# A change to a kernel

A Trainium2 kernel in raw Bass. Each change is traced through the code before it is run; then its result is given, and at the end why.

## The inputs

From the reference program:

~~~python
D_MODEL = 1024
BATCH = 1
SEQ = 512
DEPTH = 2
GRID_W = 64
CTX_LEN = 256
FOUR_GROUPS = 4
FOUR_GC = D_MODEL // 8
FOUR_WIDTH = FOUR_GROUPS * FOUR_GC
NA_HEADS = 8
NA_HEAD_DIM = D_MODEL // 16
NA_WIDTH = NA_HEADS * NA_HEAD_DIM
NA_WIN_ROWS = 8
NA_WIN_COLS = 16
POOL_SIZES = (2, 4, 8, 16)
POOL_GC = D_MODEL // len(POOL_SIZES)
MLP_HIDDEN = 4 * D_MODEL
N_MOD = 6
RMS_EPS = 1e-6
N_EVEN = (DEPTH + 1) // 2
N_ODD = DEPTH // 2
DEPTH_2 = 1
ATTN_HEAD_DIM = 64
ATTN_Q_HEADS = 16
ATTN_KV_HEADS = 2
ATTN_GROUP = ATTN_Q_HEADS // ATTN_KV_HEADS
ATTN_WIDTH = ATTN_Q_HEADS * ATTN_HEAD_DIM
ATTN_KV_WIDTH = ATTN_KV_HEADS * ATTN_HEAD_DIM
WINDOW = 128
ATTN_BLOCK = 128
HGRN_EXPAND = 128
HGRN_HEADS = D_MODEL // HGRN_EXPAND
HGRN_K = HGRN_EXPAND
HGRN_V = D_MODEL // HGRN_HEADS
HGRN_KEY_WIDTH = HGRN_HEADS * HGRN_K
HGRN_WIDTH = HGRN_HEADS * HGRN_V
CHUNK = 64
FFN_HIDDEN = -(-(8 * D_MODEL) // (3 * 256)) * 256
EPS = 1e-6
NEG_INF = -1e30
IN_WIDTH = sum(IN_SPLITS)
def setup_inputs(seed=0):
    out = dict(first_inputs(seed))
    for name, value in second_inputs(seed + 1).items():
        if name != "x":
            out[name + "_2"] = value
    return out
def setup_inputs(seed=0):
    import zlib
    import numpy as np
    out = dict(_drawn_inputs(seed))
    spreads = {}
    factors = {'norm1_g': 5.946,
     'q_norm_g': 8.0,
     'k_norm_g': 8.0,
     'rpb': 8.0,
     'norm_mix_g_2': 4.952,
     'b_in_2': 8.0,
     'attn_sinks_2': 58.927,
     'hgrn_lb_logits_2': 8.0,
     'hgrn_norm_g_2': 8.0,
     'norm_ffn_g_2': 3.247}
    for name, (base, spread) in spreads.items():
        noise = np.random.default_rng([zlib.crc32(name.encode()), seed]).standard_normal(out[name].shape)
        drawn = base * np.exp(spread * noise) if base else spread * noise
        out[name] = __import__('jax').numpy.asarray(drawn.astype(out[name].dtype))
    for name, factor in factors.items():
        out[name] = (out[name] * factor).astype(out[name].dtype)
    return out
~~~

## The kernel

This version passes the check below. Parts that the changes do not touch are left out, as marked.

~~~python
from contextlib import ExitStack
import numpy as np
import concourse.bass as bass
from concourse import mybir
F32 = mybir.dt.float32
F32R = mybir.dt.float32r
ALU = mybir.AluOpType
ACT = mybir.ActivationFunctionType
AX_X = mybir.AxisListType.X
P = 128
D = 1024
KC = D // P
S = 512
L = 256
BC = 256
# ... lines 16 to 26 left out
RAW = 4
PLAN = [("v", 2), ("k", 2), ("q", 2), ("f", 2), ("wout", 4), ("mlp0", 32), ("pool", 4), ("mlp1", 32),
        ("aq", 4), ("akv", 1), ("ga", 8), ("hgrn", 16), ("gb", 8), ("wout2", 4), ("ffn", 34)]
FIRST, _at = {}, 0
for _name, _n in PLAN:
    FIRST[_name] = _at
# ... lines 33 to 40 left out
MOD_EARLY, MOD_MID = 6, 10
C_ID, C_ONH, C_ONE, C_EPS, C_EPSQ, C_ONV, C_SEL, C_END = 0, 128, 256, 257, 258, 259, 387, 389
# ... lines 43 to 45 left out
def build_program(nc, t):
    es = ExitStack()
    with es:
# ... lines 49 to 55 left out
        uh = at("uh", [P, KC, S], F32R, o); o += 16 * KB
        ul = at("ul", [P, KC, S], F32R, o); o += 16 * KB
        sqx = at("sqx", [P, KC, S], F32, 32 * KB)
        mmid0 = at("mmid0", [P, 4, 2 * BC], F32, 24 * KB)
        mmid1 = at("mmid1", [P, 4, 2 * BC], F32, 40 * KB)
        raw = at("raw", [P, RAW, KC, BC], F32, o); o += 32 * KB
        wh = at("wh", [P, 2, KC, BC], F32R, o); o += 16 * KB
        wl = at("wl", [P, 2, KC, BC], F32R, o); o += 16 * KB
# ... lines 64 to 75 left out
        rc = at("rc", [P, 2, 4], F32, o); o += 32
        modf = at("modf", [P, 8, KC, BC], F32, A)
# ... lines 78 to 88 left out
        mraw = at("mraw", [P, 2, 4, 2 * BC], F32, A + 48 * KB)
# ... lines 90 to 107 left out
        acc = at("acc", [P, 2, 2 * BC], F32, A + 88 * KB)
# ... lines 109 to 118 left out
        zt = at("zt", [P, FG, 4, BC], F32, A + 16 * KB)
# ... lines 120 to 155 left out
        bank = [nc.alloc_psum_tensor(f"bank{i}", [P, S], F32) for i in range(8)]
        raw_full = [sem(f"raw_full{i}") for i in range(RAW)]
        split_hi, split_lo = sem("split_hi"), sem("split_lo")
# ... lines 159 to 211 left out
        ones_h = con[:, C_ONH:C_ONH + P]
        ones_v = con[:, C_ONV:C_ONV + P]
        sel = con[:, C_SEL:C_SEL + 2]
        one_col = con[:, C_ONE:C_ONE + 1]
        eps_col = con[:, C_EPS:C_EPS + 1]
        epsq_col = con[:, C_EPSQ:C_EPSQ + 1]
        def f32(x):
# ... lines 219 to 230 stand in the diff
            eng.wait_ge(bank_full[bank_of(b, 1)], used(b, q, per) + 1)
        HN = [("k", 0), ("k", 1), ("kc", 0), ("k", 2), ("k", 3), ("q", 0), ("q", 1), ("q", 2), ("q", 3), ("kc", 1)]
        HN_AFTER = {(3, -1): 0, (3, 0): 1, (3, 1): 2, (4, 0): 3, (4, 1): 4, (5, 0): 5, (5, 1): 6, (6, 0): 7, (6, 1): 8, (7, 0): 9}
        def hn_place(i):
            kind, m = HN[i]
            if kind == "kc":
                return bank[4 + m][:, :], ctx_free, kcT[:, 2 * m:2 * m + 2, :].rearrange("p a n -> p (a n)")
# ... lines 238 to 263 left out
        def mod_bank(p):
            return bank[0] if MOD_EARLY <= 2 * p < MOD_MID else bank[7]
        def mod_part(m):
            if MOD_EARLY <= m < MOD_MID:
# ... lines 268 to 296 left out
        def is_head(n):
            return 0 <= n < HG_HEADS
        PAIRS = [(hp, w) for hp in range(4) for w in range(QT)]
        def by_column(x, lo, n):
            return x.rearrange("p (r c) -> p r c", c=COLS)[:, :, lo:lo + n]
        block = es.enter_context(nc.Block())
        @block.sync
# ... lines 304 to 311 stand in the diff
                    sp.wait_ge(mod0_full, 8)
                else:
                    mod_summed(sp, m - 2, q, per)
                if m == MOD_EARLY:
                    wait_block(sp, 7)
                sp.dma_start(mod_part(m), t["w_modr"][count(m, q, per)]).then_inc(mraw_full[m % 2], 16)
            sp.dma_start(craw[:], t["c_cols"]).then_inc(c_in, 16)
# ... lines 319 to 332 left out
            for b in range(8):
                if 4 <= b + 2 <= 8:
                    load(b + 2, t["w_in"][b + 2] if b < 6 else t["w_out"][0])
                if 2 * b < MOD_EARLY:
# ... lines 337 to 346 left out
                if b == 5:
# ... lines 348 to 350 left out
                    mod_summed(sp, MOD_EARLY - 1)
# ... lines 352 to 356 left out
            for m in range(MOD_EARLY, MOD_MID):
# ... lines 358 to 366 left out
            with sp.Fori(0, 4) as q:
                for j in range(8):
                    if j == 4:
                        sp.wait_ge(ccol_full, 1)
                    load(m0 + j, (t["w1_0"] if j < 4 else t["w2_0"])[4 * q + j % 4], q, 8)
                    if j >= 2:
                        load_mod(MOD0 + j - 2, q, 6)
# ... lines 374 to 380 stand in the diff
            with sp.Fori(0, 4) as q:
                for j in range(8):
                    load(b0 + j, (t["w1_1"] if j < 4 else t["w2_1"])[4 * q + j % 4], q, 8)
            b0 = FIRST["aq"]
            for j in range(5):
                load(b0 + j, t["w_att2"][j])
                if j == 3:
# ... lines 388 to 408 left out
            for j in range(10):
                load(b0 + 24 + j, t["w_gu"][16 + j] if j < 6 else t["w_dn"][8 + j - 6, :, 0:6, :], nk=KC if j < 6 else 6)
            for k in range(KC):
                sp.wait_ge(out_ready, k + 1)
                sp.dma_start(t["out"][:, k, :], fin[:, k, :]).then_inc(out_done, 16)
            sp.wait_ge(out_done, 16 * KC)
        @block.scalar
        def _(act):
            def split(b, q=0, per=0, part=None):
# ... lines 418 to 435 stand in the diff
                    h_wait(act, name, k)
                    if k >= 2:
                        act.wait_ge(sq_added, added(name) + max(k - 2, 1))
                    elif i:
                        act.wait_ge(sum_full, i)
                    act.activation(sq[:, k % 2, 0:n], src[:, k, :], ACT.Square).then_inc(sq_ready, 1)
            def plain_highs(name, ks):
# ... lines 443 to 452 left out
            def root(name, n=S):
                i = NORM[name]
                act.wait_ge(sum_full, i + 1)
                out, c = (rrow[:, 0, :], P) if name not in ("x", "ctx") else (rc[:, 0, 0:n // P], n // P)
                act.activation(out, norm_banks(name)[0][:, 0:c], ACT.Sqrt, bias=eps_col, scale=P / D).then_inc(root_ready, 1)
            def highs(name, shift, hi, n=S, beside=None, between=None):
                i = NORM[name]
                for k in range(KC):
                    if beside is not None and k in (2, 3):
                        split(beside, part=k - 2)
                    if between is not None and k == 6:
                        between()
                    if name in EARLY and k in (4, 5):
                        split(THIRD[name], part=k - 4)
                    act.wait_ge(t_ready, 8 * i + k + 1)
                    if shift is None:
                        ins = act.activation(hi[:, k, :], tt[:, k % 2, 0:n], ACT.Copy)
# ... lines 470 to 478 left out
            split(0)
            root("x")
            def rows_out(u):
                act.wait_ge(rows_full, u + 1)
                act.activation(modrow[:, u % 2, :], bank[4 + u % 2][:, 0:2 * P], ACT.Copy).then_inc(rows_copied, 1)
# ... lines 484 to 488 left out
            for k in range(KC):
                act.wait_ge(t_ready, k + 1)
                act.activation(uh[:, k, :], tt[:, k % 2, :], ACT.Identity, bias=mx[:, k, 0, 0:1]).then_inc(uhi_ready, 1)
                if k == 3:
                    split(1)
# ... lines 494 to 506 left out
            def hn_root(i):
# ... lines 508 to 510 left out
                if HN[i][0] == "q":
                    act.activation(tt[:, i % 2], bank[6][:], ACT.Sqrt, bias=epsq_col, scale=float(DH)).then_inc(hroot_ready, 1)
                else:
                    act.activation(tt[:, i % 2], bank[6][:], ACT.Sqrt, bias=eps_col).then_inc(hroot_ready, 1)
            for b in range(8):
                if b:
                    split(b + 1)
                if b in (1, 2):
                    act.wait_ge(ctx_full, b)
                    act.activation(vc[:, :, BC * (b - 1):BC * b], bank[3 + b][:].rearrange("p (a n) -> p a n", a=2), ACT.Copy).then_inc(ctx_free, 1)
# ... lines 521 to 523 left out
                for half in range(2):
# ... lines 525 to 531 left out
                    if b < 2:
                        act.wait_ge(bank_full[bi], used(b) + 1)
                        act.activation(vnat[:, 2 * half:2 * half + 2, BC * b:BC * b + BC],
                                       bank[bi][:].rearrange("p (a n) -> p a n", a=2), ACT.Copy).then_inc(bank_free[bi], 1)
                    if b >= 6:
# ... lines 537 to 539 left out
                        act.activation(fT[:, 2 * (b - 6) + half, :], bank[bi][:], ACT.Copy).then_inc(bank_free[bi], 1)
            def y_copy(g):
# ... lines 542 to 544 left out
                act.activation(ysb[:, g % 2], bank[6 + g % 2][:].rearrange("p (a n) -> p a n", a=4), ACT.Copy).then_inc(y_ready, 1)
            y_copy(0)
            for g in range(FG):
# ... lines 548 to 550 left out
                act.activation(uh[:, g, :], bank[4 + g % 2][:], ACT.Copy).then_inc(four_hi, 1)
# ... lines 552 to 557 left out
            def copy_pt(i):
                if i >= 2:
                    act.wait_ge(o_full, i - 1)
                for e in range(2):
                    act.wait_ge(pt_full, 2 * i + e + 1)
                    act.activation(pT[:, i % 2, e, :], bank[6 + e][:], ACT.Copy).then_inc(pt_copied, 1)
            def o_high(hp):
# ... lines 565 to 567 left out
                act.activation(uh[:, 4 + hp, :].rearrange("p (r w c) -> p w r c", r=ROWS, c=QC),
                               bank[2 + hp % 2][:].rearrange("p (w r c) -> p w r c", r=ROWS, c=QC), ACT.Copy).then_inc(o_hi, 1)
# ... lines 570 to 577 left out
            for b in range(8, 12):
                split(b + 1)
# ... lines 580 to 582 left out
            split(FIRST["mlp0"] + 1)
            statistics("mlp0", (7,))
            root("mlp0")
            def mlp(layer, after):
                b0 = FIRST[f"mlp{layer}"]
                def group(q, last=False, first=False):
                    for j in range(8):
                        for half in range(2 if j < 4 else 0):
                            bi, m = bank_of(b0 + j, half), 2 * j + half
                            if first and j == 0:
# ... lines 593 to 600 left out
                        if (not last or j < 7) and not (first and j == 0):
                            split(b0 + j + 2, q, 8)
                        if last and j >= 4:
                            if j < 7 or after not in EARLY:
                                statistics(after, (2 * (j - 4), 2 * (j - 4) + 1))
                            else:
                                statistics(after, (6,))
                                split(b0 + 33)
                                statistics(after, (7,))
                if layer == 0:
                    group(0, first=True)
                with act.Fori(1 - layer, 3) as q:
                    group(q)
                group(3, True)
# ... lines 615 to 620 stand in the diff
            def pool_out(g):
                for half in range(2):
# ... lines 623 to 629 stand in the diff
            for k in range(KC):
                h_wait(act, "mlp1", k)
                act.wait_ge(sum_full, NORM["mlp1"]) if k < 2 else act.wait_ge(sq_summed, k - 1)
                act.activation(sq[:, k % 2], h[:, k, :], ACT.Square).then_inc(sq_ready, 1)
            root("mlp1")
            highs("mlp1", lambda k: mod(1, 3, k), uh)
            mlp(1, "mix2")
            highs("mix2", None, uh)
# ... lines 638 to 640 left out
            for j in range(5):
# ... lines 642 to 650 left out
                if j:
                    split(b0 + j + 2)
# ... lines 653 to 661 left out
            def copy_pt2(i):
# ... lines 663 to 666 left out
                act.activation(pT2[:, i % 2].rearrange("p (e n) -> p e n", e=2)[:, :, 0:w], bank[6][:].rearrange("p (e n) -> p e n", e=2)[:, :, 0:w], ACT.Copy).then_inc(pt2_copied, 1)
            def o2_high(c):
                act.wait_ge(o2_full, 4 * c + 4)
                act.activation(ah[:, c, :], bank[c % 2][:], ACT.Copy).then_inc(o2_hi, 1)
            for i in range(len(ITEMS2) + 3):
# ... lines 672 to 677 left out
                if i >= 8 and i % 8 in (2, 3) and i < len(ITEMS2):
                    split(FIRST["ga"] + 1 + i // 8, part=i % 8 - 2)
            o2_high(KC - 1)
            split(FIRST["ga"] + 5)
            for j in range(4):
# ... lines 683 to 686 left out
                if j < 3:
                    split(FIRST["ga"] + 6 + j)
# ... lines 689 to 716 left out
            def head_turned(n):
# ... lines 718 to 720 left out
                act.activation(krt[:].rearrange("p a n -> p (a n)"), bank[4][:], ACT.Copy).then_inc(krt_copied, 1)
# ... lines 722 to 739 left out
            def head_root(n):
# ... lines 741 to 743 left out
                act.activation(ort[:], bank[4][:], ACT.Sqrt, bias=eps_col).then_inc(oroot_ready, 1)
# ... lines 745 to 747 left out
            for p in periods(1):
                if is_head(p - 2):
                    head_root(p - 2)
                split(qf_block(p) + 1)
# ... lines 752 to 762 left out
                split(qf_block(p) + 2)
# ... lines 764 to 771 left out
            for k in range(KC):
                if k == 3:
                    split(FIRST["gb"] + 3)
                act.wait_ge(yh_ready, k + 1)
                act.activation(ah[:, k, :], yh[:, k, :], ACT.Copy).then_inc(y_hi, 1)
            gate_b(1)
            for g in (2, 3):
                gate_b(g)
                split(FIRST["gb"] + 2 + g)
            for k in range(KC):
                if k % 2 == 0 and k < 6:
                    split(FIRST["gb"] + 6 + k // 2)
                act.wait_ge(merged_ready, k + 1)
                act.activation(uh[:, k, :], merged[:, k, :], ACT.Copy).then_inc(m_hi, 1)
            for j in range(4):
                split(FIRST["wout2"] + j + 1)
# ... lines 788 to 790 left out
            split(FIRST["ffn"] + 1)
            statistics("ffn", (7,))
            root("ffn")
            highs("ffn", None, uh)
# ... lines 795 to 803 left out
            for j in range(24):
                if j % 12 < 8 and j % 2 == 0:
                    gate_units(j, j - 4 * (j // 12))
                if j:
                    split(b0 + j + 2)
            for j in range(10):
                if j < 6 and j % 2 == 0:
# ... lines 811 to 827 stand in the diff
                    if k == 0:
                        continue
                    pool.wait_ge(sq_ready, 8 * i + k + 1)
                    if k == 1:
                        if i:
                            pool.wait_ge(sum_full, i)
                        pool.tensor_tensor(sqs[:, 0:n], sq[:, 0, 0:n], sq[:, 1, 0:n], ALU.add).then_inc(sq_added, 1)
# ... lines 835 to 837 left out
            split(0)
            split(1)
# ... lines 840 to 844 left out
            def fold(g):
# ... lines 846 to 850 left out
                pool.tensor_tensor(ff[:, g, 1, 1:256], up, down, ALU.subtract).then_inc(f_folded, 1)
            for b in range(2, 9):
                split(b)
# ... lines 854 to 875 left out
            for b in range(8, 12):
                split(b + 1)
# ... lines 878 to 880 left out
            def mlp(layer, after):
                def group(q, last=False):
                    for j in range(8):
                        split(FIRST[f"mlp{layer}"] + j + 1, q, 8)
# ... lines 885 to 891 left out
            for b in range(FIRST["pool"], FIRST["pool"] + 4):
                split(b + 1)
            mlp(1, "mix2")
            for b in range(FIRST["aq"], FIRST["hgrn"]):
                split(b + 1)
            with pool.Fori(0, 4) as q:
                for j in range(4):
                    split(FIRST["hgrn"] + j + 1, q, 4)
            for b in range(FIRST["gb"], FIRST["ffn"]):
                split(b + 1)
# ... lines 902 to 905 left out
            with pool.Fori(0, 2) as q:
                for j in range(12):
                    split(FIRST["ffn"] + j + 1, q, 12)
            for j in range(10):
                if j < 9:
                    split(FIRST["ffn"] + 24 + j + 1)
                if j > 6:
                    add_squares("final", (2 * (j - 7), 2 * (j - 7) + 1))
            add_squares("final", (6,))
        @block.tensor
        def _(pe):
            def passes(out, ah_, al_, bh, bl, first, last):
                pe.matmul(out, ah_, bh, start=first, stop=False)
# ... lines 919 to 925 stand in the diff
                    if k == 0 and (per or b >= 2):
# ... lines 927 to 932 stand in the diff
                        last.then_inc(bank_full[bi], 1)
                        if after:
                            after(half)
# ... lines 936 to 942 stand in the diff
                        pe.wait_ge(bank_free[bi], used(b))
# ... lines 944 to 952 stand in the diff
                    pe.matmul(bank[5][:, 0:P], ident, ident, start=True, stop=True)
            def rows(out, src, first, last):
                for a in range(S // P):
                    ins = pe.matmul(out[32 * a:32 * a + 32, 0:P], ones_v[:, 0:32], src[:, P * a:P * a + P], start=first, stop=last, skip_group_check=True)
                return ins
            def row_sum(k):
                pe.wait_ge(sq_ready, 8 * NORM["mlp1"] + k + 1)
# ... lines 960 to 974 left out
            def norm_spread(name, n=S):
                i, rms = NORM[name], norm_banks(name)[1]
                pe.wait_ge(rstd_ready, i + 1)
                for a in range(n // P):
                    if name not in ("x", "ctx"):
                        last = pe.matmul(rms[:, P * a:P * a + P], ident[:, 32 * a:32 * a + 1].to_broadcast([P, P]), rrow[:, 1, :], start=True, stop=True)
                    else:
                        last = pe.matmul(rms[:, P * a:P * a + P], rc[:, 1, a:a + 1].to_broadcast([P, P]), ident, start=True, stop=True)
# ... lines 983 to 990 left out
            def first_product(name, b):
                def ready(k):
                    if k == 2:
                        norm_sum(name)
                    if k == 4:
                        norm_spread(name)
                    pe.wait_ge(xlo_ready, 8 * EARLY[name] + k + 1)
                product(b, *plain(name), ready=ready)
            def mod_columns(p, q=0, per=0):
                if per or p:
                    pe.wait_ge(mcol_used, p + per // 2 * q if per else p)
                mod_summed(pe, 2 * p + 1, q, per)
                for a in range(4):
                    last = pe.matmul(mod_bank(p)[:, a:a + 1], acc[:, p % 2, P * a:P * a + P], one_col, start=True, stop=True)
                last.then_inc(mcol_full, 1)
# ... lines 1006 to 1021 left out
                for k in range(KC):
                    g = k % 4
                    last = pe.matmul(bank[4 + u % 2][32 * g:32 * g + 32, 0:2 * P], csilp[:, k, :], modf[:, u, k, :], start=(k < 4), stop=(k >= 4))
                last.then_inc(rows_full, 1)
            def first_columns(u):
                pe.wait_ge(rows_copied, u + 1)
                for e in range(2):
# ... lines 1029 to 1036 stand in the diff
                    for a in range(2):
                        tok = slice(P * (2 * half + a), P * (2 * half + a) + P)
                        out, wh_, wl_ = bank[bi][:, BC * a:BC * a + BC], wh[:, b, k, :], wl[:, b, k, :]
                        pe.matmul(out, uh[:, k, tok], wh_, start=(k == 0 and a == 0), stop=False, skip_group_check=True)
                        pe.matmul(out, uh[:, k, tok], wl_, start=False, stop=False, skip_group_check=True)
                        last = pe.matmul(out, ul[:, k, tok], wh_, start=False, stop=(k == KC - 1 and a == 1), skip_group_check=True)
                    if k == KC - 1:
# ... lines 1044 to 1080 left out
            def beside(b):
                def after(half):
                    if (b, half) in HN_AFTER:
                        head_sum(HN_AFTER[b, half])
                    if (b, half) in MOD_AT:
                        mod_columns(MOD_AT[b, half])
                return after
            for b in range(2):
                for a in range(2):
                    tok = slice(P * a, P * a + P)
                    for k in range(KC):
                        last = passes(bank[4 + b][:, BC * a:BC * a + BC], uch[:, k, tok], ucl[:, k, tok], wh[:, b % 2, k, :], wl[:, b % 2, k, :], k == 0, k == KC - 1)
# ... lines 1093 to 1104 stand in the diff
                product(b, uh, ul, after=beside(b))
            pe.wait_ge(w4_in, 32)
            pe.wait_ge(ctx_free, 4)
            for g in range(FG):
                for a in range(2):
                    last = pe.matmul(bank[4 + g // 2][:, 2 * P * (g % 2) + P * a:2 * P * (g % 2) + P * a + P], cs[:, P * a:P * a + P], w4[:, g, :], start=True, stop=True)
                if g % 2:
                    last.then_inc(cw_full, 1)
            def fourier_y(g):
                if g == 0:
# ... lines 1115 to 1118 left out
                    pe.wait_ge(mcol_used, MOD_EARLY // 2)
# ... lines 1120 to 1136 left out
                for a in range(4):
                    last = pe.matmul(bank[4 + g % 2][:], ysb[:, g % 2, a, :], (dftc if a < 2 else dfts)[:, a % 2, :], start=(a == 0), stop=(a == 3))
                last.then_inc(four_full, 1)
            fourier_y(0)
            for g in range(FG):
                if g < FG - 1:
                    fourier_y(g + 1)
# ... lines 1144 to 1151 stand in the diff
                    pe.wait_ge(four_lo, 4)
                    for n in range(len(HN)):
                        hn_wait_done(pe, n)
                elif i == 1:
                    pe.wait_ge(mcol_used, MOD_MID // 2)
                    for half in range(2):
                        pe.wait_ge(bank_free[bank_of(6, half)], used(6) + 1)
# ... lines 1159 to 1198 left out
            def shift_columns(b):
                pe.wait_ge(raw_full[b % RAW], 16 * (b // RAW + 1))
                for half in range(2):
                    for k in range(KC):
                        last = pe.matmul(bank[4][:, half:half + 1], raw[:, b % RAW, k, P * half:P * half + P], mod(0, 3, k), start=(k == 0), stop=(k == KC - 1))
                last.then_inc(ccol_full, 1)
            for b in range(8, 12):
                if b == 11:
                    shift_columns(FIRST["mlp0"])
                product(b, uh, ul, ready=(lambda k: pe.wait_ge(o_lo, max(k - 3, 1))) if b == 8 else None,
                        after=(lambda half: mod_columns(5) if half == 0 else None) if b == 9 else None)
                if b % 2:
                    mod_columns(6 + (b - 8) // 2)
            def mlp(layer):
                b0, i = FIRST[f"mlp{layer}"], NORM[f"mlp{layer}"]
                def group(q, first=False):
                    for j in range(8):
                        if first and j == 0:
                            first_product("mlp0", b0)
                        elif j < 4:
                            product(b0 + j, uh, ul, q, 8, ready=normed(f"mlp{layer}") if j == (1 if first else 0) else None)
                        else:
                            product(b0 + j, ah, al, q, 8,
                                    ready=(lambda k: pe.wait_ge(a_lo, SQ0 + 32 * layer + k + 1 + 8 * q)) if j == 4 else None)
                        if layer == 0 and j in ((2, 4, 6) if first else (1, 3, 5)):
                            mod_columns(MOD0 // 2 + (j - 1) // 2, q, 6)
# ... lines 1225 to 1231 left out
            for g in range(FG):
                product_by_token(b0 + g, first=2 * g, nk=2, ready=normed("pool"))
# ... lines 1234 to 1249 left out
                last.then_inc(yp_full, 1)
                if m >= 2:
                    row_sum(m - 2)
            normalise("mlp1")
            mlp(1)
            b0 = FIRST["aq"]
            first_product("mix2", b0)
# ... lines 1257 to 1263 stand in the diff
                    pe.wait_ge(bank_free[bi], used(b, q, per))
                    if half == (0 if first_by_token else 1):
                        for a in range(4):
                            tok = slice(P * a, P * a + P)
                            for k in range(KC):
                                last = passes(bank[bi][:, P * a:P * a + P], uh[:, k, tok], ul[:, k, tok], wh[:, b % 2, k, w], wl[:, b % 2, k, w], k == 0, k == KC - 1)
                    else:
                        for k in range(KC):
                            last = passes(bank[bi][:], wh[:, b % 2, k, w], wl[:, b % 2, k, w], uh[:, k, :], ul[:, k, :], k == 0, k == KC - 1)
# ... lines 1273 to 1300 left out
                pe.wait_ge(pt2_copied, i + 1)
                for e in range(2):
                    for a in range(keys2(n) // P):
                        last = pe.matmul(bank[c % 2][64 * e:64 * e + 64, P * n:P * n + P], av[:, max(0, n - 1) + a, 64 * e:64 * e + 64],
                                         pT2[:, i % 2, P * (2 * e + a):P * (2 * e + a) + P], start=(a == 0), stop=(a == keys2(n) // P - 1))
                last.then_inc(o2_full, 1)
            def gate_part(i):
# ... lines 1308 to 1314 stand in the diff
                w = slice(P * half, P * half + P)
                for k in (2 * (i % 4), 2 * (i % 4) + 1):
                    last = passes(bank[7][:], wh[:, b % 2, k, w], wl[:, b % 2, k, w], uh[:, k, :], ul[:, k, :], k == 0, k == KC - 1)
                if i % 4 == 3:
                    last.then_inc(bank_full[bank_of(b, half)], 1)
            for i in range(len(ITEMS2) + 4):
                if i < len(ITEMS2):
# ... lines 1322 to 1329 left out
            for j in range(4, 8):
                product(FIRST["ga"] + j, ah, al, ready=(lambda k: pe.wait_ge(o2_lo, k + 1)) if j == 4 else None)
# ... lines 1332 to 1362 left out
                    w = slice(P * a, P * a + P)
                    pe.matmul(bank[5][:, w], hv[:, n // 2 % 2, a, P * (n % 2):P * (n % 2) + P], att[:, w], start=True, stop=False)
                    for j in (2 * a, 2 * a + 1):
                        c = slice(64 * j, 64 * j + 64)
                        last = pe.matmul(bank[5][:, c], st[:, j, :], qb[:, c], start=False, stop=(j % 2 == 1))
                last.then_inc(oh_full, 1)
            def out_sum(n):
# ... lines 1370 to 1376 stand in the diff
                    for a in range(2):
                        tok = slice(P * (2 * half + a), P * (2 * half + a) + P)
                        for k in range(KC):
                            last = passes(bank[bi][:, BC * a:BC * a + BC], uh[:, k, tok], ul[:, k, tok], wh[:, b % 2, k, :], wl[:, b % 2, k, :], k == 0, k == KC - 1)
                else:
                    w = slice(P * half, P * half + P)
                    for k in range(KC):
                        last = passes(bank[bi][:], wh[:, b % 2, k, w], wl[:, b % 2, k, w], uh[:, k, :], ul[:, k, :], k == 0, k == KC - 1)
# ... lines 1385 to 1399 left out
            for j in range(2, 8):
                if j < 4:
                    product(FIRST["gb"] + j, uh, ul)
                else:
                    product(FIRST["gb"] + j, ah, al, ready=(lambda k: pe.wait_ge(y_lo, k + 1)) if j == 4 else None)
            for j in range(4):
                product(FIRST["wout2"] + j, uh, ul, ready=(lambda k: pe.wait_ge(m_lo, k + 1)) if j == 0 else None)
            b0 = FIRST["ffn"]
            first_product("ffn", b0)
            for q in range(2):
                for j in range(1 - q, 12):
                    if j < 8:
                        product(b0 + 12 * q + j, uh, ul, ready=normed("ffn") if not q and j == 1 else None)
                    else:
                        product(b0 + 12 * q + j, ah, al, ready=(lambda k: pe.wait_ge(z_lo, k + 1 + 8 * q)) if j == 8 else None)
            for j in range(10):
                if j < 6:
                    product(b0 + 24 + j, uh, ul)
                else:
                    product(b0 + 24 + j, ah, al, nk=6, ready=(lambda k: pe.wait_ge(z_lo, 16 + k + 1)) if j == 6 else None)
            normalise("final")
        @block.vector
        def _(dve):
            def norm_factor(name, n=S):
# ... lines 1424 to 1429 left out
                else:
                    dve.reciprocal(rc[:, 1, 0:c], rc[:, 0, 0:c]).then_inc(rstd_ready, 1)
# ... lines 1432 to 1439 left out
            def norm(name, src, gain, shift, hi, lo, n=S):
# ... lines 1441 to 1446 left out
                def low(k):
                    dve.wait_ge(uhi_ready, 8 * i + k + 1)
                    if shift is None:
                        ins = dve.tensor_tensor(lo[:, k, :], tt[:, k % 2, 0:n], f32(hi[:, k, :]), ALU.subtract)
                    else:
                        ins = dve.scalar_tensor_tensor(lo[:, k, :], tt[:, k % 2, 0:n], shift(k), f32(hi[:, k, :]), ALU.add, ALU.subtract)
# ... lines 1453 to 1467 left out
            def plain_lows(name, ks):
                hi, lo = plain(name)
                for k in ks:
                    dve.wait_ge(xhi_ready, 8 * EARLY[name] + k + 1)
                    dve.scalar_tensor_tensor(lo[:, k, :], h[:, k, :], plain_gain(name, k), f32(hi[:, k, :]), ALU.mult, ALU.subtract).then_inc(xlo_ready, 1)
# ... lines 1473 to 1483 left out
            def mod_sum(m, q=0, per=0):
                n, p = (4 * m + 4 * per * q, m // 2 + per // 2 * q) if per else (4 * m, m // 2)
                a, part, k0 = acc[:, m // 2 % 2], mod_part(m), 4 * (m % 2)
                dve.wait_ge(mraw_full[m % 2], 16 * (m // 2 + 1) + 8 * per * q if per else 16 * (m // 2 + 1))
                if m % 2 == 0:
                    if per and m == MOD0:
                        dve.wait_ge(mcol_full, p)
                    elif m >= 4:
                        dve.wait_ge(mcol_full, p - 1)
                    dve.tensor_scalar(a, part[:, 0], csil[:, 0, 0:1], None, ALU.mult).then_inc(macc, 1)
                for k in range(1 - m % 2, 4):
                    dve.wait_ge(macc, n + k)
                    dve.scalar_tensor_tensor(a, part[:, k], csil[:, k0 + k, 0:1], a, ALU.mult, ALU.add).then_inc(macc, 1)
            def mod_store(p, q=0, per=0):
                dve.wait_ge(mcol_full, p + 1 + per // 2 * q if per else p + 1)
                c = 16 + 4 * p
                if per:
                    c = c + 2 * per * q
                    out, b = modc[:, bass.ds(c, 4)], bmod[:, bass.ds(c, 4)]
                else:
                    out, b = modc[:, c:c + 4], bmod[:, c:c + 4]
                dve.tensor_tensor(out, mod_bank(p)[:, 0:4], b, ALU.add).then_inc(mcol_used, 1)
# ... lines 1506 to 1517 left out
            norm("x", h, lambda k: gain_x(k, 0), lambda k: mx[:, k, 0, 0:1], uh, ul)
# ... lines 1519 to 1532 left out
            for p in range(3):
                mod_sum(2 * p)
                mod_sum(2 * p + 1)
                if p:
                    mod_store(p - 1)
            for b in range(3, 8):
                for half in (-1, 0, 1):
                    if (b, half) in HN_AFTER:
                        hn_scale(HN_AFTER[b, half])
                    if (b, half) == (3, 0):
                        mod_store(2)
            for a in range(2):
                dve.wait_ge(cw_full, a + 1)
                dve.tensor_copy(cw[:, 2 * a:2 * a + 2, :].rearrange("p a n -> p (a n)"), bank[4 + a][:]).then_inc(cw_ready, 1)
            mod_sum(MOD_EARLY)
            mod_sum(MOD_EARLY + 1)
# ... lines 1549 to 1559 stand in the diff
                    dve.wait_ge(pt_full, 2 * (i - 2))
                else:
                    dve.wait_ge(four_full, 4)
                for e in range(2):
                    dve.wait_ge(tm_ready, 2 * i + e + 1)
                    dve.tensor_tensor_reduce(sc[:, i % 3, e, :], bank[S_BANKS[i % 2][e]][:], tm[:, i % 2, e, :], -1.0, 3e38, ALU.add, ALU.min,
                                             stat[:, 3 + 10 * (i % 2), e:e + 1]).then_inc(smax, 1)
# ... lines 1567 to 1573 left out
            def o_low(hp):
                dve.wait_ge(o_hi, hp + 1)
                for w in range(QT):
                    out = by_column(ul[:, 4 + hp, :], QC * w, QC)
                    src = bank[2 + hp % 2][:, P * w:P * w + P].rearrange("p (r c) -> p r c", c=QC)
                    last = dve.tensor_tensor(out, src, by_column(f32(uh[:, 4 + hp, :]), QC * w, QC), ALU.subtract)
# ... lines 1580 to 1596 left out
            mod_sum(MOD_MID)
            mod_sum(MOD_MID + 1)
            for b in range(8, 12):
# ... lines 1600 to 1606 left out
                if b == 8:
                    mod_sum(12)
                    mod_store(5)
                    dve.wait_ge(mcol_used, 6)
                    gain_of(2, modc[:, 32:40], vec[:, V_G2:V_G2 + 8])
                    mod_sum(13)
                if b % 2:
                    mod_store(6 + (b - 8) // 2)
                if b in (9, 10):
                    mod_sum(b + 5)
            plain_lows("mlp0", (6, 7))
            dve.wait_ge(mcol_used, MOD0 // 2)
            def mlp(layer):
                b0, n0 = FIRST[f"mlp{layer}"], 32 * layer
                def group(q, last=False, first=False):
                    for j in range(8):
                        if first and j == 0:
                            first_scale("mlp0", b0)
                        if layer == 0 and j < 6:
                            mod_sum(MOD0 + j, q, 6)
                        for half in range(2):
# ... lines 1628 to 1635 left out
                            if first and j == 0:
# ... lines 1637 to 1642 left out
                            dve.tensor_tensor(al[:, m], v1[:, m % 2], f32(ah[:, m]), ALU.subtract).then_inc(a_lo, 1)
                        if layer == 0 and j in ((2, 4, 6) if first else (1, 3, 5)):
                            mod_store(MOD0 // 2 + (j - 1) // 2, q, 6)
                if layer == 0:
                    group(0, first=True)
# ... lines 1648 to 1655 left out
            norm("mlp0", h, lambda k: gm[:, 2, k:k + 1], lambda k: mod(0, 3, k), uh, ul)
# ... lines 1657 to 1663 left out
            norm("pool", h, lambda k: gm[:, 3, k:k + 1], lambda k: mod(1, 0, k), uh, ul)
# ... lines 1665 to 1669 left out
            norm("mlp1", h, lambda k: gm[:, 4, k:k + 1], lambda k: mod(1, 3, k), uh, ul)
            mlp(1)
            dve.tensor_tensor(lbs[:, 0, :], vec[:, V_LB:V_LB + 8], vec[:, V_LB + 8:V_LB + 16], ALU.subtract).then_inc(lb_ready, 1)
            dve.tensor_scalar(lbs[:, 2, :], vec[:, V_BHF:V_BHF + 8], -1.0, None, ALU.mult).then_inc(lb_ready, 0 + 1)
            norm_factor("mix2")
            norm("mix2", h, lambda k: vec[:, V_MIX + k:V_MIX + k + 1], None, uh, ul)
# ... lines 1676 to 1703 left out
            def o2_low(c):
                dve.wait_ge(o2_hi, c + 1)
                dve.tensor_tensor(al[:, c, :], bank[c % 2][:], f32(ah[:, c, :]), ALU.subtract).then_inc(o2_lo, 1)
# ... lines 1707 to 1728 left out
            def merged_low(k):
                dve.wait_ge(m_hi, k + 1)
                dve.tensor_tensor(ul[:, k, :], merged[:, k, :], f32(uh[:, k, :]), ALU.subtract).then_inc(m_lo, 1)
# ... lines 1732 to 1784 left out
            def head_scan(n):
# ... lines 1786 to 1794 left out
                dve.tensor_tensor(ex[:, 0].rearrange("p (j t) -> p j t", t=64), c, c[:, :, 31:32].to_broadcast([P, 8, 64]), ALU.subtract).then_inc(diff_ready, 1)
                dve.tensor_tensor(ex[:, 3].rearrange("p (j t) -> p j t", t=64), c[:, :, 63:64].to_broadcast([P, 8, 64]), c, ALU.subtract).then_inc(diff_ready, 1)
# ... lines 1797 to 1803 left out
            def pair_values(n, half):
# ... lines 1805 to 1810 left out
                dve.tensor_tensor(hv[:, i % 2, 2 * half:2 * half + 2, :], bank[bi][:].rearrange("p (a n) -> p a n", a=2), row.to_broadcast([P, 2, BC]), ALU.add)\
# ... lines 1812 to 1846 left out
            for k in range(KC):
                dve.wait_ge(y_hi, k + 1)
                dve.tensor_tensor(al[:, k, :], yh[:, k, :], f32(ah[:, k, :]), ALU.subtract).then_inc(y_lo, 1)
# ... lines 1850 to 1857 left out
            norm("ffn", h, lambda k: vec[:, V_FFN + k:V_FFN + k + 1], None, uh, ul)
            b0 = FIRST["ffn"]
            dve.memset(stat[:, 4, 0:1], 0.0).then_inc(gz_ready, SQ0)
            def hidden(j, n, m0):
# ... lines 1862 to 1870 left out
                for half in range(2):
# ... lines 1872 to 1877 left out
                    dve.tensor_tensor(al[:, m], gz[:, half], f32(ah[:, m]), ALU.subtract).then_inc(z_lo, 1)
# ... lines 1879 to 1896 left out
def blocks(w, kc=KC):
    rows, cols = w.shape
    return np.ascontiguousarray(w.reshape(rows // P, P, cols // BC, BC).transpose(2, 1, 0, 3))
# ... lines 1900 to 1902 left out
def layout(i):
# ... lines 1904 to 1909 left out
    t["w_modr"] = np.concatenate([i["w_mod"][0][:, 2048:], i["w_mod"][1]], axis=1).reshape(2, 4, P, 20, 2 * BC).transpose(3, 0, 2, 1, 4).reshape(40, P, 4, 2 * BC)
# ... lines 1911 to 1934 left out
    gate, up = (i[n][0].reshape(D, 11, 1, BC) for n in ("w_ffn_gate_2", "w_ffn_up_2"))
    t["w_gu"] = blocks(np.concatenate([gate, up], axis=2).reshape(D, 22 * BC))
# ... lines 1937 to 1939 left out
    t["w_pool"] = i["w_pool"][0].reshape(4, 2, P, BC).transpose(0, 2, 1, 3)
# ... lines 1941 to 1999 left out
~~~

## The check

Each version is built for the chip and then run in the instruction-level simulator with its race detector on. The run must end, and the outputs must be finite and agree with the reference within bounds. A version can fail by a data race, a semaphore race, a deadlock, NaN or inf, wrong values, a read of memory that it has not written, or a refusal by the build. The simulator fills memory that was never written with NaN and refuses most reads of bytes that still belong to an earlier tile.

## Change 1, to the kernel above

~~~diff
--- before.py
+++ after.py
@@ -219,12 +219,18 @@
             return x.bitcast(F32)
         def mod(layer, j, k):
             return modc[:, 48 * layer + 8 * j + k:48 * layer + 8 * j + k + 1]
+        def place(b, per=0):
+            if chunks_of(b, per) == 2:
+                return b % 2, 2 * ((b - FIRST["pool"]) // 2)
+            return b % 2, 0
         def bank_of(b, half):
             return 2 * (b % 2) + half
         def used(b, q=0, per=0):
             return b // 2 + (per // 2) * q if per else b // 2
         def count(b, q=0, per=0):
             return b + per * q if per else b
+        def lows(b, quarter=4, q=0, per=0):
+            return 4 * b + quarter + 4 * per * q if per else 4 * b + quarter
         def chunks_of(b, per=0):
             return 2 if not per and FIRST["pool"] <= b < FIRST["pool"] + 4 else KC
         def wait_block(eng, b, q=0, per=0):
@@ -304,8 +310,8 @@
         def _(sp):
             def load(b, src, q=0, per=0, nk=KC):
                 if per or b >= RAW:
-                    sp.wait_ge(split_hi, count(b - RAW + 1, q, per))
-                    sp.wait_ge(split_lo, count(b - RAW + 1, q, per))
+                    sp.wait_ge(split_hi, lows(b - RAW, 4, q, per))
+                    sp.wait_ge(split_lo, lows(b - RAW, 4, q, per))
                 sp.dma_start(raw[:, b % RAW, 0:nk, :], src).then_inc(raw_full[b % RAW], 16)
             def load_mod(m, q=0, per=0):
                 if m < 2 and not per:
@@ -374,7 +380,7 @@
             b0 = FIRST["pool"]
             for g in range(FG):
                 load(b0 + g, t["w_pool"][g], nk=2)
-                if g == 0:
+                if g == 1:
                     wait_block(sp, FIRST["pool"] - 1)
                     sp.dma_start(band[:], t["band"]).then_inc(band_in, 16)
             b0 = FIRST["mlp1"]
@@ -418,18 +424,18 @@
                 s = b % RAW
                 nk = chunks_of(b, per)
                 if part == 1:
-                    act.activation(wh[:, b % 2, nk // 2:nk], raw[:, s, nk // 2:nk], ACT.Copy).then_inc(split_hi, 1)
+                    act.activation(wh[:, b % 2, nk // 2:nk], raw[:, s, nk // 2:nk], ACT.Copy).then_inc(split_hi, 4)
                     return
                 act.wait_ge(raw_full[s], 16 * (b // RAW + 1) + 16 * (per // RAW) * q if per else 16 * (b // RAW + 1))
-                if per or b >= 2:
+                slot, c = place(b, per)
+                if (per or b >= 2) and not c:
                     act.wait_ge(bank_full[bank_of(b, 1)], used(b, q, per))
                 if 2 <= b < 4:
                     act.wait_ge(ctx_full, b - 1)
-                nk = chunks_of(b, per)
                 if part == 0:
                     act.activation(wh[:, b % 2, 0:nk // 2], raw[:, s, 0:nk // 2], ACT.Copy)
                     return
-                act.activation(wh[:, b % 2, 0:nk], raw[:, s, 0:nk], ACT.Copy).then_inc(split_hi, 1)
+                act.activation(wh[:, slot, c:c + nk], raw[:, s, 0:nk], ACT.Copy).then_inc(split_hi, 4)
             def squares(name, src, ks, n=S):
                 i = NORM[name]
                 for k in ks:
@@ -615,6 +621,7 @@
                 root(after)
                 if layer == 0:
                     split(b0 + 33)
+                    split(b0 + 34)
             highs("mlp0", lambda k: mod(0, 3, k), uh)
             mlp(0, "pool")
             b0 = FIRST["pool"]
@@ -623,7 +630,10 @@
                     bi = bank_of(b0 + g, half)
                     act.wait_ge(bank_full[bi], used(b0 + g) + 1)
                     act.activation(zt[:, g, 2 * half:2 * half + 2, :], bank[bi][:].rearrange("p (a n) -> p a n", a=2), ACT.Copy).then_inc(bank_free[bi], 1)
-                split(b0 + g + 2)
+                if g == 0:
+                    split(b0 + 3)
+                if g >= 2:
+                    split(b0 + g + 2)
             highs("pool", lambda k: mod(1, 0, k), uh, between=lambda: pool_out(0))
             for g in range(1, FG):
                 pool_out(g)
@@ -811,17 +821,19 @@
                     gate_units(24 + j, 16 + j)
                 if j < 8:
                     split(b0 + 24 + j + 2)
+                if j == 9:
+                    act.activation(rc[:, 0, 0:1], eps_col, ACT.Sqrt)
                 if j >= 6:
                     squares("final", h, (2 * (j - 6), 2 * (j - 6) + 1))
             root("final")
         @block.gpsimd
         def _(pool):
             def split(b, q=0, per=0):
-                pool.wait_ge(split_hi, count(b, q, per) + 1)
+                pool.wait_ge(split_hi, lows(b, 4, q, per))
                 nk = chunks_of(b, per)
+                slot, c = place(b, per)
                 for k in range(0, nk, 2):
-                    last = pool.tensor_tensor(wl[:, b % 2, k:k + 2], raw[:, b % RAW, k:k + 2], f32(wh[:, b % 2, k:k + 2]), ALU.subtract)
-                last.then_inc(split_lo, 1)
+                    pool.tensor_tensor(wl[:, slot, c + k:c + k + 2], raw[:, b % RAW, k:k + 2], f32(wh[:, slot, c + k:c + k + 2]), ALU.subtract).then_inc(split_lo, 8 // nk)
             def add_squares(name, ks, n=S):
                 i, sqs = NORM[name], norm_sqs(name)
                 for k in ks:
@@ -919,7 +931,8 @@
                 pe.matmul(out, ah_, bl, start=False, stop=False)
                 return pe.matmul(out, al_, bh, start=False, stop=last)
             def product(b, xh, xl, q=0, per=0, nk=KC, ready=None, after=None):
-                pe.wait_ge(split_lo, count(b, q, per) + 1)
+                if per:
+                    pe.wait_ge(split_lo, lows(b, 4, q, per))
                 order = [(k, half) for k in range(nk) for half in range(2)] if ready else [(k, half) for half in range(2) for k in range(nk)]
                 for k, half in order:
                     bi = bank_of(b, half)
@@ -927,6 +940,8 @@
                         pe.wait_ge(bank_free[bi], used(b, q, per))
                     if ready and not half:
                         ready(k)
+                    if not per and not half and k % 2 == 0:
+                        pe.wait_ge(split_lo, lows(b, k // 2 + 1))
                     w = slice(P * half, P * half + P)
                     last = passes(bank[bi][:], wh[:, b % 2, k, w], wl[:, b % 2, k, w], xh[:, k, :], xl[:, k, :], k == 0, k == nk - 1)
                     if k == nk - 1:
@@ -936,7 +951,7 @@
             def normed(name):
                 return lambda k: pe.wait_ge(ulo_ready, 8 * NORM[name] + k + 1)
             def product_by_token(b, first=0, nk=KC, ready=None):
-                pe.wait_ge(split_lo, b + 1)
+                c = place(b)[1]
                 for half in range(2):
                     bi = bank_of(b, half)
                     if b >= 2:
@@ -944,9 +959,12 @@
                     for a in range(2):
                         tok = slice(P * (2 * half + a), P * (2 * half + a) + P)
                         for k in range(nk):
-                            if ready and half == 0 and a == 0:
-                                ready(first + k)
-                            last = passes(bank[bi][:, BC * a:BC * a + BC], uh[:, first + k, tok], ul[:, first + k, tok], wh[:, b % 2, k, :], wl[:, b % 2, k, :], k == 0, k == nk - 1)
+                            if half == 0 and a == 0:
+                                if ready:
+                                    ready(first + k)
+                                if k % 2 == 0:
+                                    pe.wait_ge(split_lo, lows(b, k // 2 + 1 if nk == KC else 4))
+                            last = passes(bank[bi][:, BC * a:BC * a + BC], uh[:, first + k, tok], ul[:, first + k, tok], wh[:, b % 2, c + k, :], wl[:, b % 2, c + k, :], k == 0, k == nk - 1)
                     last.then_inc(bank_full[bi], 1)
             def keep_clock(n):
                 for _ in range(n):
@@ -1029,8 +1047,7 @@
                     last = pe.matmul(bank[4 + u % 2][:, 2 * P + 2 * e:2 * P + 2 * e + 2], modrow[:, u % 2, P * e:P * e + P], sel, start=True, stop=True)
                 last.then_inc(mod0_full, 1)
             def chunk_products(b, k):
-                if k == 0:
-                    pe.wait_ge(split_lo, b + 1)
+                pe.wait_ge(split_lo, lows(b, k // 2 + 1))
                 pe.wait_ge(ulo_ready, k + 1)
                 for half in range(2):
                     bi = bank_of(b, half)
@@ -1093,12 +1110,13 @@
                 last.then_inc(ctx_full, 1)
             mod_columns(0)
             for b in range(2, 8):
-                pe.wait_ge(split_lo, b + 1)
                 if b < 4:
                     pe.wait_ge(ctx_free, b - 1)
                     for half in range(2):
                         w = slice(P * half, P * half + P)
                         for k in range(KC):
+                            if not half and k % 2 == 0:
+                                pe.wait_ge(split_lo, lows(b, k // 2 + 1))
                             last = passes(bank[2 + b][:, L * half:L * half + L], wh[:, b % 2, k, w], wl[:, b % 2, k, w], uch[:, k, :], ucl[:, k, :], k == 0, k == KC - 1)
                     last.then_inc(ctx_full, 1)
                     beside(b)(-1)
@@ -1144,8 +1162,8 @@
                 fourier_out(g)
                 if g == 0:
                     pe.wait_ge(bank_free[bank_of(6, 0)], used(6) + 1)
-                elif g < 3:
-                    mod_columns(MOD_EARLY // 2 + g - 1)
+                elif g % 2:
+                    mod_columns(MOD_EARLY // 2 + g // 2)
             def scores(i):
                 hp, w = PAIRS[i]
                 if i == 0:
@@ -1257,7 +1275,7 @@
             for j in range(1, 4):
                 product(b0 + j, uh, ul, ready=normed("mix2") if j == 1 else None)
             def half_and_half(b, first_by_token, q=0, per=0):
-                pe.wait_ge(split_lo, count(b, q, per) + 1)
+                pe.wait_ge(split_lo, lows(b, 4, q, per))
                 for half in range(2):
                     bi = bank_of(b, half)
                     w = slice(P * half, P * half + P)
@@ -1308,7 +1326,7 @@
                 g = i // 4
                 b, half = FIRST["ga"] + g // 2, g % 2
                 if i % 4 == 0:
-                    pe.wait_ge(split_lo, b + 1)
+                    pe.wait_ge(split_lo, lows(b))
                     if g:
                         pb = FIRST["ga"] + (g - 1) // 2
                         pe.wait_ge(bank_free[bank_of(pb, (g - 1) % 2)], used(pb) + 1)
@@ -1370,7 +1388,7 @@
                 pe.wait_ge(osq_ready, n + 1)
                 pe.matmul(bank[4][:], ones_v, osq[:], start=True, stop=True).then_inc(osum_full, 1)
             def unit(b, half):
-                pe.wait_ge(split_lo, b + 1)
+                pe.wait_ge(split_lo, lows(b))
                 bi = bank_of(b, half)
                 pe.wait_ge(bank_free[bi], used(b))
                 if b < FIRST["gb"] and (b - FIRST["hgrn"]) % 4 == 1:
@@ -1549,11 +1567,10 @@
             for g in range(FG):
                 dve.wait_ge(four_hi, g + 1)
                 dve.tensor_tensor(ul[:, g, :], bank[4 + g % 2][:], f32(uh[:, g, :]), ALU.subtract).then_inc(four_lo, 1)
-                if g == 0:
-                    mod_sum(MOD_EARLY + 2)
-                    mod_sum(MOD_EARLY + 3)
                 if g < 2:
-                    mod_store(MOD_EARLY // 2 + g)
+                    mod_sum(MOD_EARLY + 2 + g)
+                if g % 2:
+                    mod_store(MOD_EARLY // 2 + g // 2)
             def row_max(i):
                 dve.wait_ge(s_full, i + 1)
                 if i >= 3:
~~~

### Trace

1. Hunks in order.
- Helpers: `place(b)` gives a slot and first chunk; `lows` gives thresholds four times larger.
- SP `load`: waits on `split_hi`/`split_lo` in the new scale. The `band` load moves from g == 0 to g == 1.
- ACT `split`: increments by 4; pool blocks write `wh[:, slot, c:c+nk]`, with no `bank_full` wait when c is nonzero.
- ACT order: `split(b0 + 34)` is added after the mlp0 root. `pool_out` steps split b0+3 at g = 0, then b0+4 and b0+5 at g = 2, 3. A one-column Sqrt into `rc` comes at ffn j == 9.
- Pool `split`: each two-chunk subtraction increments `split_lo` by `8 // nk`.
- PE `product`, `product_by_token`, `chunk_products` and the context products: a wait per pair of chunks. `half_and_half`, `gate_part` and `unit`: rescaled full waits.
- PE/DVE: `mod_columns`, `mod_sum` and `mod_store` are respread over g in the Fourier part.

2. Scale. PLAN gives v 0, k 2, q 4, f 6, wout 8, mlp0 12, pool 44, mlp1 48, aq 80, akv 84, ga 85, hgrn 93, gb 109, wout2 117, ffn 121 to 154. ACT adds 4 per block (a `part` 1 call adds 4, `part` 0 adds none). The Pool engine adds 4 x 1 for nk = 8 and 1 x 4 for nk = 2. `load` for block b waits for 4(b-4)+4 = 4(b-3), four times the old b-3; in loops 4·per·q is added. The Pool wait of 4b+4 on `split_hi` matches. The total is 620, beside `raw_full` values that also reach about 624. The scale closes.

3. Pool blocks. 44 takes slot 0 c 0, 45 slot 1 c 0, 46 slot 0 c 2, 47 slot 1 c 2. ACT order is 45, 46 after the root, 47 at g = 0, 48 and 49 at g = 2, 3, then mlp1 from 50. Block 46 needs slot 0 free of block 42: `split(44)` already waited for that. Block 48 waits for `bank_full[1]` >= 24, so block 46 is finished. `product_by_token` reads `c + k` with the full wait 4b+4. This closes for PE readers.

4. Block 44 is special. Both engines split it through the mlp0 loop as b = 20, q = 3, per = 8, so nk is 8 and the Pool engine reads `wh[:, 0, 2:4]` for it. Can ACT's `split(46)` overwrite those chunks first? ACT runs `root(after)` earlier, which waits for `sum_full`. That sum needs the squares of chunks 6 and 7, taken from block 43's result. The Pool lines that place `add_squares` in the mlp loop (885 to 891) are left out. If they follow the split in the j = 7 trip, as the ffn loop does, the chain orders the overwrite. No fault is shown here.

5. Deadlock from `band`? SP now issues loads 44 and 45, then waits for block 43, then loads 46. Block 43 needs its own split, MLP operands and its banks freed by DVE; ACT reaches `split(46)` after the root, which itself needs block 43. No cycle follows.

6. `mod` moves. DVE g = 0 runs `mod_sum(8)`, which waits for `mcol_full` >= 3; columns 0, 1 and 2 are issued before. At g = 1 it runs `mod_sum(9)` into acc slot 0, then `mod_store(3)`, fed by PE's `mod_columns(3)` at g = 1 from acc slot 1. At g = 3 PE runs `mod_columns(4)` after `mcol_used` >= 4, and DVE stores it. Both use bank 0, freed by the g == 0 wait. The later wait for `mcol_used` >= 5 still guards `scores(1)`. Closed.

7. Quarter waits at nk = 8. `product` waits for 4b+1 to 4b+4 at k = 0, 2, 4, 6 in half 0, and half 1 of each pair follows it in PE order. Each count has one incrementing engine. ACT's whole-block high copy precedes all four Pool subtractions. `chunk_products` and the context products also reach quarter 4. Before `bank_full` rises, every Pool read of `wh` is therefore known to be over.

8. Does every caller have nk = 8? The tail has `product(b0 + 24 + j, ah, al, nk=6, ready=...)` for j = 6 to 9, blocks 151 to 154. Its k runs 0 to 5, so waits occur at k = 0, 2, 4 only: for block 151 they are 605, 606, 607. But `chunks_of(151)` returns KC = 8, so the Pool engine performs four subtractions. The fourth reads `wh[:, 1, 6:8]` and raises `split_lo` to 608. PE never waits for that count before finishing block 151. The old wait for the whole block did cover it.

9. Who overwrites `wh[:, 1, 6:8]` next? ACT at j == 6 runs `split(b0 + 24 + j + 2)`, block 153. It copies `wh[:, 1, 0:8]` from `raw[:, 1, 0:8]`. Its waits:
- `raw_full[1]` for block 153. SP's `load(153)` waited for `split_lo` >= lows(149) = 600, not 608.
- `bank_full[3]` >= 76, raised by PE's last product of block 151, which knows of 607.
Can another path carry 608? PE's z_lo waits depend on gate and up blocks through 150, hence 604. PE's wait for 609 in block 152 follows the `bank_full` increment of 151. ACT's final squares stand after this split in the same trip, and `gate_units` stops before j = 6. Program order on ACT says nothing about Pool. No path remains.

10. The pair is thus Pool's fourth read of `wh[:, 1, 6:8]` for block 151 against ACT's write for block 153, unordered. Block 152 against 154 in slot 0 repeats it: the squares of trip j = 6 wait for `h`, and their k = 0, 1 cases do not wait for `sq_added`. The values at stake are unused chunks, so the output would stay right; the bytes are still the same memory. In time the Pool read is probably long over, but nothing enforces it.

11. The Sqrt into `rc[:, 0, 0:1]` reads the constant `eps_col` and writes one fp32 column of SBUF. Its only printed reader is the DVE reciprocal of the x/ctx norms, long finished. The operand is legal.

12. Weighing: rescaling, pool placement and modulation order hold as far as printed; step 4 rests partly on unseen lines. The firm fault is the missing fourth-quarter wait for nk = 6 products. It leaves an ACT write unordered with a Pool read on every schedule. The forecast is a data race on `wh` in the ffn tail.

Verdict before the run: it fails with a data race (chance of passing: 22 in 100).

### Result

The version failed with a data race.

~~~text
RaceCondition: Single-core race (core 0)
WRITE(wh_56) without proper synchronization with prior op READ(wh_56) which is Pool instruction #682, but this WRITE is only synchronized with Pool instructions through #681.
Prior Instruction I-3509 :  PL TensorTensor out=[dt.float32r@wl_57_set+3584:[[4096, 128], [1, 512]]] in=[dt.float32@raw_55_set+7680:[[8192, 128], [1, 512]], dt.float32@wh_56_set+3584:[[4096, 128], [1, 512]]] op=AluOpType.subtract  update:S[split_lo]++1
Current Instruction I-2729 : ACT Activation out=[dt.float32r@wh_56_set+2048:[[4096, 128], [1, 2048]]] in=[dt.float32@raw_55_set+2048:[[8192, 128], [1, 2048]], 0, 1, 0] func=ActivationFunctionType.Copy  update:S[split_hi]+=4
~~~

## Trying a fix

Steps 8 to 10 found this. The READ at `wh_56_set+3584` is slot 1, chunk 6, with raw slot 3 (block 151); the WRITE from raw slot 1 is block 153. Pool #682 carries increment 608; `product` stops at 607. Its last pair must wait for quarter 4.

~~~diff
--- before.py
+++ after.py
@@ -942,5 +942,5 @@
                         ready(k)
                     if not per and not half and k % 2 == 0:
-                        pe.wait_ge(split_lo, lows(b, k // 2 + 1))
+                        pe.wait_ge(split_lo, lows(b, k // 2 + 1 if k + 2 < nk else 4))
                     w = slice(P * half, P * half + P)
                     last = passes(bank[bi][:], wh[:, b % 2, k, w], wl[:, b % 2, k, w], xh[:, k, :], xl[:, k, :], k == 0, k == nk - 1)
~~~

For nk=6 the wait at k = 4 becomes 608 for block 151 and 612 for block 152, so the `bank_full` increment that ACT awaits now follows the Pool engine's fourth read. For nk=8 nothing changes. The Pool engine's split needs `split_hi` and no later product, so no cycle arises. The remaining risk is a second fault behind this one, likely small because the race lies near the end. Chance of passing: 88 in 100.

The patched version passed the check.

The run confirms that the longer last wait cures the fault for the check and that no second fault showed behind it; the patched version was not run on a chip. With `nk=6`, PE's last pair now waits for a subtraction whose result it never multiplies. Letting `chunks_of` give six for those blocks would be another place, but the increments of `8 // nk` would then need rescaling.

## Why change 1 failed

The rule comes from the message: a write must be synchronised with earlier reads of the same bytes, even bytes that no product uses. Before the change, `product` waited for `count(b, q, per) + 1`, which covered the whole block whatever `nk` was. By the code a chip's output would not suffer: the late read feeds only `wl[:, 1, 6:8]`, and blocks 151 to 154 all multiply six chunks.

On a chip. Only the checker objects to this; by the code and the pages no harm to the result on a chip follows (not run).

The trace in hindsight. The forecast was right. Step 8 decided it, by comparing the three waits of an `nk=6` product with the four subtractions that `chunks_of` implies, and step 9 by finding no other path for 608. Both hold. Step 4 rested on left-out Pool lines ("If they follow the split"); the patched version keeps that placement and passed, so the check finds no fault there. Step 10's second pair, block 152 against 154, had the same cause, and the same patched line covers it with a wait for 612.

To carry over. When a whole-block semaphore wait is divided into per-chunk waits, compare the consumer's last threshold with the producer's final count for every caller's `nk`, because a buffer's reuse may rely on that final count even for chunks nobody multiplies.
